# A change to a kernel

A Trainium2 kernel in raw Bass. Each change is traced through the code before it is run; then its result is given, and at the end why.

## The inputs

From the reference program:

~~~python
D_MODEL = 1024
BATCH = 1
SEQ = 512
DEPTH = 2
DEC_BATCH = 1
DEC_SEQ = 32
PAST_LEN = 256
CHUNK = 64
D_MIX = D_MODEL
A_HEADS = 4
A_DV = (D_MIX // 2) // A_HEADS
A_DK = A_DV // 2
A_RANK = 16
A_TAU = 16.0
A_QK = A_HEADS * A_DK
A_VW = A_HEADS * A_DV
B_HEADS = 8
B_HD = (D_MIX // 2) // B_HEADS
B_W = B_HEADS * B_HD
B_LEFT_CHUNKS = 8
B_LEFT = B_LEFT_CHUNKS * CHUNK
REL_CLIP = 128
SPLITS = (A_QK, A_QK, A_VW, A_RANK, A_VW, B_W, B_W, B_W)
N_IN = A_QK + A_QK + A_VW + A_RANK + A_VW + B_W + B_W + B_W
D_FF = 2816
EPS = 1e-6
kernel_name = "hybrid_gla_chunkband_streaming_step"
_drawn_inputs = setup_inputs
def setup_inputs(seed: int = 0) -> dict:
    key = jax.random.key(seed)
    ks = jax.random.split(key, 24)
    nrm = lambda k, shape, scale: jax.random.normal(k, shape, jnp.float32) * scale
    W = min(B_LEFT, PAST_LEN)
    return {
        "x_prompt": nrm(ks[0], (BATCH, SEQ, D_MODEL), 1.0),
        "x_sample": nrm(ks[1], (DEC_BATCH, DEC_SEQ, D_MODEL), 1.0),
        "state_gla": nrm(ks[2], (DEPTH, DEC_BATCH, A_HEADS, A_DK, A_DV), 1.0),
        "cache_k": nrm(ks[3], (DEPTH, DEC_BATCH, W, B_HEADS, B_HD), 1.0),
        "cache_v": nrm(ks[4], (DEPTH, DEC_BATCH, W, B_HEADS, B_HD), 1.0),
        "norm_ffn1": 1.0 + nrm(ks[5], (DEPTH, D_MODEL), 0.02),
        "w_ffn1_gate": nrm(ks[6], (DEPTH, D_MODEL, D_FF), D_MODEL ** -0.5),
        "w_ffn1_up": nrm(ks[7], (DEPTH, D_MODEL, D_FF), D_MODEL ** -0.5),
        "w_ffn1_down": nrm(ks[8], (DEPTH, D_FF, D_MODEL), D_FF ** -0.5),
        "norm_mix": 1.0 + nrm(ks[9], (DEPTH, D_MODEL), 0.02),
        "w_in": nrm(ks[10], (DEPTH, D_MODEL, N_IN), D_MODEL ** -0.5),
        "w_alpha": nrm(ks[11], (DEPTH, A_RANK, A_QK), A_RANK ** -0.5),
        "b_alpha": nrm(ks[12], (DEPTH, A_QK), 0.1),
        "gla_norm": 1.0 + nrm(ks[13], (DEPTH, A_DV), 0.02),
        "attn_bias": nrm(ks[14], (DEPTH, B_HEADS, 2 * REL_CLIP + 1), 0.5),
        "attn_norm": 1.0 + nrm(ks[15], (DEPTH, B_HD), 0.02),
        "w_out": nrm(ks[16], (DEPTH, D_MIX, D_MODEL), D_MIX ** -0.5),
        "norm_ffn2": 1.0 + nrm(ks[17], (DEPTH, D_MODEL), 0.02),
        "w_ffn2_gate": nrm(ks[18], (DEPTH, D_MODEL, D_FF), D_MODEL ** -0.5),
        "w_ffn2_up": nrm(ks[19], (DEPTH, D_MODEL, D_FF), D_MODEL ** -0.5),
        "w_ffn2_down": nrm(ks[20], (DEPTH, D_FF, D_MODEL), D_FF ** -0.5),
        "final_norm": 1.0 + nrm(ks[21], (D_MODEL,), 0.02),
    }
def setup_inputs(seed=0):
    import zlib
    import numpy as np
    out = dict(_drawn_inputs(seed))
    spreads = {}
    factors = {'norm_ffn1': 3.46,
     'gla_norm': 18.368,
     'attn_norm': 11.804,
     'norm_ffn2': 6.444,
     'final_norm': 7.512}
    for name, (base, spread) in spreads.items():
        noise = np.random.default_rng([zlib.crc32(name.encode()), seed]).standard_normal(out[name].shape)
        drawn = base * np.exp(spread * noise) if base else spread * noise
        out[name] = __import__('jax').numpy.asarray(drawn.astype(out[name].dtype))
    for name, factor in factors.items():
        out[name] = (out[name] * factor).astype(out[name].dtype)
    return out
~~~

## The kernel

This version passes the check below. Parts that the changes do not touch are left out, as marked.

~~~python
from contextlib import ExitStack
import concourse.bass as bass
from concourse import mybir
from concourse.alu_op_type import AluOpType as ALU
f32 = mybir.dt.float32
f32r = mybir.dt.float32r
i32 = mybir.dt.int32
ACT = mybir.ActivationFunctionType
AX = mybir.AxisListType
P = 128
DEPTH = 2
D_MODEL = 1024
D_FF = 2816
SEQ, DEC = 512, 32
T = SEQ + DEC
HALF = T // 2
KT = D_MODEL // P
FT = D_FF // P
FINAL_DVE = KT - 2
GROUPS = [(0, 3), (3, 7), (7, 11)]
BLOCKS = FT
SUB = 4 * P
CH = 64
A_HEADS, A_DK, A_DV, RANK = 4, 64, 128, 16
B_HEADS, HD = 8, 64
# ... lines 26 to 28 left out
BAND = 512
# ... lines 30 to 69 left out
PAIRED = [0, 4, 1, 5, 2, 6, 3, 7]
STRAIGHT = list(range(KT))
EVENS, ODDS = [0, 2, 4, 6], [1, 3, 5, 7]
EVENS_FIRST = EVENS + ODDS
X_SUMS = DOWN_UNITS + KT + DOWN_UNITS
PRODUCTS = ["a11", "a12", "s1", "s2", "s4", "s3", "a22"]
BANK = {"a11": "A", "a12": "B", "s1": "C", "s2": "A", "s4": "C", "s3": "A", "a22": "D"}
TAKEN = ["a11", "s1", "s2", "a22"]
IN_ORDER = [(p, kk) for p in PRODUCTS for kk in range(4)]
FIRST_THREE = [(p, kk) for p in ("a11", "a12", "s1") for kk in range(3)]
LAST_OF_THREE = [(p, 3) for p in ("a11", "a12", "s1")]
REST = [(p, kk) for p in ("s4", "s3") for kk in range(4)] + [("a22", 3)]
# ... lines 82 to 89 stand in the diff
    layer, no = divmod(f, 2)
    return layer * UNITS + (FFN2 if no else 0) + g * KT + n
def first_block(f, g):
# ... lines 93 to 101 left out
        for g, (i0, i1) in enumerate(GROUPS):
# ... lines 103 to 105 left out
RAW_ORDER = raw_order()
# ... lines 107 to 109 left out
VECTORS = {"g1": (DEPTH + 1) * KT, "gm": DEPTH * KT, "g2": DEPTH * KT, "ggla": DEPTH, "gatt": DEPTH, "balpha": 2 * DEPTH}
class Signal:
    def __init__(self, sem, events):
        self.sem, self.events, self.said = sem, list(events), []
# ... lines 114 to 122 left out
def encoder_step(nc, xT, bias_rev, vectors,
# ... lines 124 to 126 left out
    with ctx:
        def sb(name, shape, dt=f32, scope=ctx):
            return scope.enter_context(nc.sbuf_tensor(name, shape, dt))
        def sem(name):
            return ctx.enter_context(nc.semaphore(name))
# ... lines 132 to 134 left out
        raw = [sb(f"raw{s}", [P, 2 * SUB]) for s in range(2)]
        wh = [sb(f"wh{s}", [P, 2 * SUB], f32r) for s in range(2)]
        wl = [sb(f"wl{s}", [P, 2 * SUB], f32r) for s in range(2)]
        S = sb("S", [P, T])
        sq_acc = sb("sq_acc", [P, T])
        sq_tmp = sb("sq_tmp", [P, T])
        tmp = sb("tmp", [P, 2, T])
        sil = sb("sil", [P, T])
        ones = sb("ones", [P, P])
        ident = sb("ident", [P, P])
        vec = sb("vec", [P, sum(VECTORS.values())])
        first = {name: sum(list(VECTORS.values())[:n]) for n, name in enumerate(VECTORS)}
        g1, gm, g2, ggla, gatt, balpha = (vec[:, first[name]:first[name] + VECTORS[name]] for name in VECTORS)
        eps = sb("eps", [P, 1])
        restart = sb("restart", [P, T])
# ... lines 150 to 157 left out
        with ExitStack() as ffn_scope:
            with ExitStack() as stage_scope:
                zf4 = sb("zf4", [P, 4, 8, HALF], f32, stage_scope)
            hh = sb("hh", [P, KT, T], f32r, ffn_scope)
            hl = sb("hl", [P, KT, T], f32r, ffn_scope)
            zxh = sb("zxh", [P, 3, 4, HALF], f32r, ffn_scope)
            zxl = sb("zxl", [P, 3, 4, HALF], f32r, ffn_scope)
            yh = sb("yh", [P, 2 * SUB], f32r, ffn_scope)
            yl = sb("yl", [P, 2 * SUB], f32r, ffn_scope)
            qh = sb("qh", [P, SUB], f32r, ffn_scope)
            ql = sb("ql", [P, SUB], f32r, ffn_scope)
            raw_y = [sb(f"raw_y{s}", [P, 2, SUB], f32, ffn_scope) for s in range(2)]
            raw_q = [sb(f"raw_q{s}", [P, SUB], f32, ffn_scope) for s in range(2)]
            raw_v = sb("raw_v", [P, 2 * SUB], f32, ffn_scope)
            ev = sb("ev", [P, 2, 2, T], f32, ffn_scope)
            tk = sb("tk", [P, 2, 2, 2, HALF], f32, ffn_scope)
# ... lines 174 to 191 left out
        sc = sb("sc", [P, 4, BAND])
        pt = sb("pt", [P, 4, BAND])
        oB = sb("oB", [P, NTT, 512])
# ... lines 195 to 206 stand in the diff
            return px[(n % 4) // 2][:, n % 2, :]
        def pair(s, side=None):
            return (side or pu)[s][:, :, 0:HALF]
        def sides(f, g):
            return (px, pu) if (g + (f == 2)) % 2 == 0 else (pu, px)
        def block_banks(b):
            f, i = b // BLOCKS, b % BLOCKS // 2
# ... lines 214 to 219 stand in the diff
        def across(banks):
            return banks[:, :, :].rearrange("p a b -> p (a b)")[:, 0:T]
        def quads(half):
            return half[:, 0:4, :].rearrange("p a (b t) -> p (a b) t", b=2)
        def combined(z):
            return z[:, :, :].rearrange("p (c k) (b t) -> p c (k b) t", c=4, b=2)
        def two(row):
            return row.rearrange("p (a b) -> p a b", a=2)
# ... lines 228 to 233 stand in the diff
        skew_stored = sem("skew_stored")
        const_made = sem("const_made")
        ext_made = sem("ext_made")
        raw_loaded = [sem(f"raw_loaded{s}") for s in range(2)]
# ... lines 238 to 240 left out
        evacuated = sem("evacuated")
# ... lines 242 to 246 left out
        rms_ready = sem("rms_ready")
        S_ready = sem("S_ready")
        silu_ready = sem("silu_ready")
        y_loaded = [sem(f"y_loaded{s}") for s in range(2)]
        y_summed = [sem(f"y_summed{s}") for s in range(2)]
        q_loaded = [sem(f"q_loaded{s}") for s in range(2)]
        v_part = sem("v_part")
        v_made = sem("v_made")
        x_hi, y_hi, v_hi, q_hi = sem("x_hi"), sem("y_hi"), sem("v_hi"), sem("q_hi")
        x_lo, y_lo, v_lo, q_lo = sem("x_lo"), sem("y_lo"), sem("v_lo"), sem("q_lo")
        prod_done = sem("prod_done")
        taken = sem("taken")
        quad_made = sem("quad_made")
        scaled = sem("scaled")
        hid_made = sem("hid_made")
        hid_hi = sem("hid_hi")
        hid_ready = sem("hid_ready")
# ... lines 264 to 266 left out
        zb_hi, zb_lo, zt_hi, zt_lo = sem("zb_hi"), sem("zb_lo"), sem("zt_hi"), sem("zt_lo")
# ... lines 268 to 323 left out
            engine.wait_ge(outs, OUTS * (layer + 1))
        def product(b, p):
            return len(PRODUCTS) * b + PRODUCTS.index(p) + 1
# ... lines 327 to 334 stand in the diff
            if kind == "U":
                wait_for(engine, state_made, layer, (u[1], u[2], 1))
            elif u in act_free.at:
# ... lines 338 to 340 left out
        block = ctx.enter_context(nc.Block())
        @block.sync
        def _(sp):
            x_rows = xT.rearrange("(k p) t -> p k t", p=P)
# ... lines 345 to 357 stand in the diff
                    kind, old = RAW_ORDER[n - 2]
                    if kind == "block":
                        sp.wait_ge(x_lo, old + 1)
                        sp.wait_ge(v_made, old + 1)
                    else:
                        sp.wait_ge(lo_ready, old + 3)
                return raw[n % 2], raw_loaded[n % 2]
            def load(U, columns, src):
                buf, loaded = raw_left(("unit", U))
                rows = RANK if columns == 2 * P else P
                sp.dma_start(buf[0:rows, 0:columns], src).then_inc(loaded, 16)
            def block_loads(b, w):
# ... lines 370 to 392 stand in the diff
                        if n == 1 and i1 < BLOCKS // 2:
                            for mat in range(2):
                                side_loads(f * BLOCKS + 2 * i1 + mat, gate_up[layer, i1, mat])
# ... lines 396 to 421 left out
        def _(pool):
# ... lines 423 to 437 left out
            def sums(b, gate_up):
                layer, i, mat = b // (2 * BLOCKS), b % BLOCKS // 2, b % 2
                pool.wait_ge(y_loaded[b % 2], 16 * (b // 2 + 1))
                pool.dma_start(raw_y[b % 2][:, :, :], gate_up[layer, i, mat, 1].rearrange("p (t c) -> p t c", t=2),
                               accum_op=ALU.add).then_inc(y_summed[b % 2], 16)
            def ffn_sums(f, gate_up):
                for n in range(2, BLOCKS):
# ... lines 445 to 452 stand in the diff
            def skews(n0):
                for n in (n0, n0 + 2):
                    l, h = n // B_HEADS, n % B_HEADS
# ... lines 456 to 510 left out
            for m in range(FINAL_DVE, KT):
                pool.wait_ge(gained, m + 1 - FINAL_DVE)
                pool.wait_ge(S_ready, 3 * DEPTH + 1)
                pool.tensor_tensor(x[:, m, :], x[:, m, :], S[:, :], ALU.mult).then_inc(y_ready_pool, 1)
# ... lines 515 to 520 stand in the diff
                for n, (w, z) in enumerate(((unit_hi, hi), (unit_hi, lo), (unit_lo, hi))):
                    for a in range(2):
                        mm = pe.matmul(out[:, a, 0:HALF], w[slot][:, k * P:(k + 1) * P],
# ... lines 524 to 526 left out
            def products(U, slot, k_tiles, hi, lo, before_k=None, order=None, freed=None, out=None):
                pe.wait_ge(lo_ready, U + 3)
                pe.wait_ge(evacuated, U + 1)
                for n, k in enumerate(order or range(k_tiles)):
                    if before_k is not None:
                        before_k(n)
                    mm = k_products(slot, k, hi, lo, n == 0, n == k_tiles - 1, out)
                    if freed and n < k_tiles - 1:
                        mm.then_inc(*z_free.of((freed, k)))
                mm.then_inc(unit_done, 1)
# ... lines 537 to 547 stand in the diff
            def first_unit(U, norm):
                def before_k(k):
                    pe.wait_ge(z_ready, norm // 3 * KT + (k + 1))
                    if k == KT - 2:
                        pe.wait_ge(evacuated, U + 1)
                        stats(norm)
                products(U, 0, KT, zh, zl, before_k)
            weights = {"a11": (wh[0], wl[0], 0), "a12": (wh[0], wl[0], SUB), "s1": (yh, yl, SUB), "s2": (wh[1], wl[1], 0),
                       "s4": (wh[1], wl[1], SUB), "s3": (yh, yl, 0), "a22": (qh, ql, 0)}
            weights_lo = {"a11": x_lo, "s1": y_lo, "s2": v_lo, "a22": q_lo}
            tokens = {"a11": (zxh, zxl, 0), "a12": (zxh, zxl, 1), "s1": (zxh, zxl, 2), "a22": (combined(zh), combined(zl), 0),
# ... lines 559 to 564 stand in the diff
                out = {"A": ad[:, 0, 0:HALF], "B": bc[:, 0, 0:HALF], "C": bc[:, 1, 0:HALF], "D": ad[:, 1, 0:HALF]}
                first = i == 0 and mat == 0
                if any(i == i0 for i0, _ in GROUPS):
                    g = [i0 for i0, _ in GROUPS].index(i)
                    if mat == 1 and down_unit(f, g, 0):
# ... lines 570 to 581 stand in the diff
                            pe.wait_ge(weights_lo[p], b + 1)
                        if p in after_copy:
                            pe.wait_ge(taken, copied(b, after_copy[p]))
                    if first:
                        pe.wait_ge(zb_lo if p in ("a11", "a12", "s1") else zt_lo, 4 * f + kk + 1)
                    lhs = slice(at + kk * P, at + (kk + 1) * P)
                    opens = p in ("a11", "a12", "s1", "a22") and kk == 0
                    for n, (w, z) in enumerate(((w_hi, z_hi), (w_hi, z_lo), (w_lo, z_hi))):
                        mm = pe.matmul(out[BANK[p]], w[:, lhs], z[:, c, kk, :], start=(opens and n == 0),
                                       stop=(kk == 3 and n == 2), skip_group_check=True)
# ... lines 592 to 599 stand in the diff
                tiles = 2 * (i1 - i0)
                U = down_unit(f, g, 0)
                side = sides(f, g)[0]
                pe.wait_ge(quad_made, 2 * (first_block(f, g) + tiles - 2) + 2)
                for lo, hi in ((0, tiles - 2), (tiles - 2, tiles)):
                    for s in range(2):
                        if lo == 0:
                            pe.wait_ge(lo_ready, U + s + 3)
                        for k in range(lo, hi):
                            if s == 0 and k % 2 == 0:
                                pe.wait_ge(hid_ready, f * (BLOCKS // 2) + i0 + k // 2 + 1)
                            mm = k_products(s, k, hh, hl, k == 0, k == tiles - 1, side[s])
                        if hi == tiles:
                            mm.then_inc(unit_done, 1)
                for n in range(2, KT):
                    products(U + n, n % 3, tiles, hh, hl, out=side[n % 2])
# ... lines 616 to 621 stand in the diff
            def use(layer, u):
                n = use_no[u]
# ... lines 624 to 626 left out
            def transposes(layer, u, blocks, rows_in, rows_out):
                out = use(layer, u)
                for n, b in enumerate(blocks):
                    mm = pe.transpose(out[0:rows_out, n * rows_in:(n + 1) * rows_in], b, ident[0:rows_in, 0:rows_in])
                mm.then_inc(*pe_out.of(u))
            pe.wait_ge(const_made, 11)
            for layer in range(0, DEPTH):
                ffn(2 * layer)
                norm = 3 * layer + 1
# ... lines 636 to 642 left out
                for t, dst in ((0, pu[1]), (1, px[0])):
                    for a in range(2):
                        for n, (w, z) in enumerate(((wh, agh), (wh, agl), (wl, agh))):
                            mm = pe.matmul(dst[:, a, 0:HALF], w[1][0:RANK, t * P:(t + 1) * P],
# ... lines 647 to 806 left out
                for half in (EVENS, ODDS):
                    for s in range(2):
# ... lines 809 to 811 left out
                        for k in half:
                            mm = k_products(s, k, zh, zl, k == EVENS[0], k == ODDS[-1])
# ... lines 814 to 821 left out
        def _(act):
# ... lines 823 to 828 left out
            def norm_hi(m, gain, wait):
                wait()
                act.activation(zh[:, m, :], x[:, m, :], ACT.Copy, scale=gain).then_inc(zh_ready, 1)
            def rms_of(norm):
                act.wait_ge(stats_done, norm + 1)
# ... lines 834 to 841 stand in the diff
                    act.wait_ge(sq_step, (norm - 1) * SQ_ADDS + n - 2)
                dst = sq_acc if n == 0 else sil if n % 2 else sq_tmp
                act.activation(dst[:, :], x[:, m, :], ACT.Square).then_inc(sq_made if n == KT - 1 else sq_tile, 1)
# ... lines 845 to 872 stand in the diff
                if f == 0:
                    act.wait_ge(x_loaded[kk], 16)
                else:
# ... lines 876 to 881 stand in the diff
                    if between is not None:
                        between()
                    act.wait_ge(x_summed, x_sum(f // 2 * 3 + f % 2 * 2, 2 * kk + 1))
                else:
                    act.wait_ge(x_loaded[kk + 4], 16)
# ... lines 887 to 889 left out
            def b_split(f, kk):
                act.wait_ge(z_part, 4 * f + kk + 1)
                act.activation(zxh[:, :, kk, :], staged(f, kk)[:, 0:3, :], ACT.Copy).then_inc(zb_hi, 1)
            def t_split(f, kk):
                act.wait_ge(z_made, 2 * (4 * f + kk) + 2)
                act.activation(combined(zh)[:, :, kk, :], staged(f, kk)[:, 3:7, :], ACT.Copy).then_inc(zt_hi, 1)
# ... lines 896 to 900 left out
            def block_end(b):
                if b % 2 == 0:
                    act.wait_ge(scaled, b // 2 + 1)
                    act.activation(ev[:, 0, :, :], ev[:, 0, :, :], ACT.Silu).then_inc(silu_ready, 1)
                else:
                    f, i = b // BLOCKS, b % BLOCKS // 2
                    i0 = max(i0 for i0, _ in GROUPS if i0 <= i)
                    act.wait_ge(hid_made, b // 2 + 1)
                    if i == i0 and f + i:
                        act.wait_ge(unit_done, down_unit(f, [i0 for i0, _ in GROUPS].index(i0), 0) + 2)
# ... lines 911 to 918 stand in the diff
                    if f % 2:
                        t_split(f, 3)
                    square(f // 2 * 3 + f % 2 * 2, KT - 1, PAIRED[-1])
                if after is not None:
                    x_split(after)
# ... lines 924 to 935 stand in the diff
                else:
                    run_split(b, 1)
# ... lines 938 to 940 left out
                if after is not None:
                    q_split(after)
                else:
                    run_split(b, 2)
                    block_end(b)
            def run_split(b, n):
                f = b // BLOCKS
                g = [2 * i1 - 1 for _, i1 in GROUPS].index(b % BLOCKS)
                U, columns = down_unit(f, g, n), 2 * (GROUPS[g][1] - GROUPS[g][0]) * P
                raw_there(act, ("unit", U))
                act.wait_ge(prod_done, product(b, ("a12", "s4", "s3")[n]))
                act.activation(unit_hi[n][:, 0:columns], raw_of(("unit", U))[:, 0:columns], ACT.Copy).then_inc(hi_ready, 1)
            def down(f, g):
# ... lines 954 to 957 left out
                for n in range(KT):
# ... lines 959 to 978 left out
                    elif after is not None and n == 7:
                        v_split(after)
                    if last and f == 3:
# ... lines 982 to 1012 stand in the diff
                U = layer * UNITS
                rms_of(3 * layer + 1)
                split_hi(U + MIX + 2, 0, KT * P)
                act.wait_ge(evacuated, U + MIX + 3)
                act.activation(agh[:, :], agf[:, :], ACT.Copy).then_inc(*act_gate.of("ag_hi"))
# ... lines 1018 to 1149 left out
        def _(dve):
# ... lines 1151 to 1160 left out
            def token_factor(norm):
                dve.wait_ge(rms_ready, 2 * norm + 2)
                dve.reciprocal(S[:, :], S[:, :]).then_inc(S_ready, 1)
                dve.wait_ge(S_ready, norm + 1)
            def square_sum(norm, n):
                dve.wait_ge(sq_tile, (norm - 1) * SQ_TILES + n + 1)
# ... lines 1167 to 1176 stand in the diff
                        square_sum(norm, n - 2)
                    if n < 6 or norm % 3 == 0:
                        square_sum(norm, n - 1)
            def x_split(b):
                dve.wait_ge(x_hi, b + 1)
                n = RAW_POS["block", b]
                dve.tensor_tensor(wl[0][:, :], raw[n % 2][:, :], wh[0][:, :].bitcast(f32), ALU.subtract).then_inc(x_lo, 1)
            def y_split(b):
                dve.wait_ge(y_hi, b + 1)
                dve.tensor_tensor(yl[:, :], raw_y[b % 2][:, :, :].rearrange("p t c -> p (t c)"), yh[:, :].bitcast(f32),
                                  ALU.subtract).then_inc(y_lo, 1)
            def v_split(b):
                dve.wait_ge(v_hi, b + 1)
                dve.tensor_tensor(wl[1][:, :], raw_v[:, :], wh[1][:, :].bitcast(f32), ALU.subtract).then_inc(v_lo, 1)
            def q_split(b):
                dve.wait_ge(q_hi, b + 1)
                dve.tensor_tensor(ql[:, :], raw_q[b % 2][:, :], qh[:, :].bitcast(f32), ALU.subtract).then_inc(q_lo, 1)
# ... lines 1194 to 1200 stand in the diff
                dve.wait_ge(v_part, b + 1)
                dve.tensor_tensor(raw_v[:, SUB:2 * SUB], raw_v[:, 0:SUB], raw[n % 2][:, SUB:2 * SUB],
                                  ALU.add).then_inc(v_made, 1)
# ... lines 1204 to 1206 left out
            def z_first(f, kk):
                zf = staged(f, kk)
                half = [P, 2, HALF]
                dve.wait_ge(z_staged, 2 * (4 * f + kk) + 2)
                dve.tensor_tensor(zf[:, 2:7:4, :], zf[:, 0:6:5, :], zf[:, 7:8, :].to_broadcast(half),
                                  ALU.subtract).then_inc(z_part, 1)
            def z_rest(f, kk):
                zf = staged(f, kk)
                dve.wait_ge(z_part, 4 * f + kk + 1)
                dve.scalar_tensor_tensor(out=zf[:, 4, :], in0=zf[:, 2, :], scalar=-1.0, in1=zf[:, 5, :], op0=ALU.mult,
                                         op1=ALU.subtract).then_inc(z_made, 1)
                dve.wait_ge(z_made, 2 * (4 * f + kk) + 1)
                dve.tensor_tensor(zf[:, 3, :], zf[:, 1, :], zf[:, 4, :], ALU.add).then_inc(z_made, 1)
            def b_split(f, kk):
                dve.wait_ge(zb_hi, 4 * f + kk + 1)
                dve.tensor_tensor(zxl[:, :, kk, :], staged(f, kk)[:, 0:3, :], zxh[:, :, kk, :].bitcast(f32),
                                  ALU.subtract).then_inc(zb_lo, 1)
            def t_split(f, kk):
                dve.wait_ge(zt_hi, 4 * f + kk + 1)
                dve.tensor_tensor(combined(zl)[:, :, kk, :], staged(f, kk)[:, 3:7, :],
                                  combined(zh)[:, :, kk, :].bitcast(f32), ALU.subtract).then_inc(zt_lo, 1)
            def quads(b, half):
                bc, ad = block_banks(b)
                part = tk[:, b % 2, half, :, :]
                dve.wait_ge(taken, copied(b, "a22" if half else "s2"))
                dve.wait_ge(prod_done, product(b, "a22" if half else "s4"))
# ... lines 1233 to 1238 stand in the diff
                                      ALU.mult).then_inc(scaled, 1)
                else:
                    pair = b // 2
                    dve.wait_ge(quad_made, 2 * b + 2)
                    dve.wait_ge(silu_ready, pair + 1)
                    dve.tensor_tensor(ev[:, 1, :, :], ev[:, 0, :, :], ev[:, 1, :, :], ALU.mult).then_inc(hid_made, 1)
            def hidden_lo(b):
                f, i = b // BLOCKS, b % BLOCKS // 2
                at = 2 * (i - max(i0 for i0, _ in GROUPS if i0 <= i))
                dve.wait_ge(hid_hi, b // 2 + 1)
                dve.tensor_tensor(hl[:, at:at + 2, :], ev[:, 1, :, :], hh[:, at:at + 2, :].bitcast(f32),
                                  ALU.subtract).then_inc(hid_ready, 1)
            def block(b, begins, after):
                if after is not None:
                    x_split(after)
                else:
# ... lines 1255 to 1265 stand in the diff
                    y_split(after)
                else:
                    run_split(b, 1)
# ... lines 1269 to 1281 left out
            def down(f, g):
# ... lines 1283 to 1287 left out
                for n, m in enumerate(down_order(f)):
# ... lines 1289 to 1318 left out
                    elif after is not None and n == 7:
                        v_split(after)
                if last and f == 1:
# ... lines 1322 to 1332 stand in the diff
                              ALU.mult).then_inc(ext_made, 1)
# ... lines 1334 to 1362 stand in the diff
                dve.tensor_tensor(two(dst), pair(slot), two(S[:, :]), ALU.mult).then_inc(evacuated, 1)
                split_lo(U + 2, slot, columns)
            for layer in range(0, DEPTH):
# ... lines 1366 to 1491 left out
                        dve.tensor_copy(kend[0:rows, n, :], bank(use_no[("KT", n)])[0:rows, 0:256])\
# ... lines 1493 to 1648 left out
~~~

## The check

Each version is built for the chip and then run in the instruction-level simulator with its race detector on. The run must end, and the outputs must be finite and agree with the reference within bounds. A version can fail by a data race, a semaphore race, a deadlock, NaN or inf, wrong values, a read of memory that it has not written, or a refusal by the build. The simulator fills memory that was never written with NaN and refuses most reads of bytes that still belong to an earlier tile.

## Change 1, to the kernel above

~~~diff
--- before.py
+++ after.py
@@ -82,8 +82,8 @@
 AFTER_MIXER = (FIRST_THREE + [("a22", 0), ("a22", 1)] + LAST_OF_THREE + [("s2", kk) for kk in range(3)] + [("a22", 2), ("s2", 3)]
                + REST)
 AFTER_DOWN = FIRST_THREE + [("a22", kk) for kk in range(3)] + LAST_OF_THREE + [("s2", kk) for kk in range(4)] + REST
-FIRST_ORDER = ([(p, kk) for p in ("a11", "a12", "s1") for kk in range(3)] + [(p, 3) for p in ("a11", "a12", "s1")] + [("s2", kk) for kk in range(3)] + [("a22", kk) for kk in range(3)]
-               + [("s2", 3)] + [(p, kk) for p in ("s4", "s3") for kk in range(4)] + [("a22", 3)])
+FIRST_PAIR = ([(0, 0), (0, 1), (1, 0), (1, 1), (0, 2), (1, 2), (0, 3), (1, 3)]
+              + [(u, kk) for u in (2, 3) for kk in range(4)])
 def down_order(f):
     return PAIRED if f == 1 else STRAIGHT
 def down_unit(f, g, n):
@@ -195,12 +195,16 @@
         nmax = sb("nmax", [P, NTT, B_HEADS])
         rsum = sb("rsum", [P, NTT, B_HEADS])
         rinv = sb("rinv", [P, NTT, B_HEADS])
-        first_squares = [ev[:, 1, n, :] for n in range(2)] + [tk[:, 1, n, :, :].rearrange("p a b -> p (a b)") for n in range(2)]
-        first_squares += [tmp[:, 0, :], tmp[:, 1, :], sil[:, :], sq_tmp[:, :]]
+        first_squares = [tmp[:, 0, :], tmp[:, 1, :], sil[:, :], sq_tmp[:, :], sq_acc[:, :], S[:, :], tmp[:, 1, :], sq_tmp[:, :]]
+        first_sums = [first_squares[n] for n in (0, 2, 4, 5, 6, 7)]
+        first_raw = [raw[0][:, :], raw_y[0][:, :, :].rearrange("p t c -> p (t c)"),
+                     raw[1][:, :], raw_y[1][:, :, :].rearrange("p t c -> p (t c)")]
+        first_hi, first_lo = [wh[0], yh, wh[1], yh], [wl[0], yl, wl[1], yl]
         unit_hi, unit_lo = wh + [yh], wl + [yl]
         squares_out = tmp[:, :, :].rearrange("p a t -> p (a t)")
         pu = [ctx.enter_context(nc.psum_tensor(f"pu{s}", [P, 2, 512], f32)) for s in range(2)]
         px = [ctx.enter_context(nc.psum_tensor(f"px{s}", [P, 2, 512], f32)) for s in range(2)]
+        first_banks = px + pu
         skew = nc.dram_tensor("skew", [DEPTH, B_HEADS, P, BAND], f32, kind="Internal").ap()
         ext_dram = nc.dram_tensor("ext_dram", [DEPTH * B_HEADS, EXT], f32, kind="Internal").ap()
         def bank(n):
@@ -214,6 +218,8 @@
             return sides(f, sum(i >= i0 for i0, _ in GROUPS) - 1)[b % 2]
         def sums_in(norm):
             layer, n = divmod(norm, 3)
+            if norm == 0:
+                return [half[:, 1, 0:HALF] for half in px]
             if n == 1 or norm == 3 * DEPTH:
                 return [px[0][:, a, 0:HALF] for a in range(2)]
             return [half[:, 1, 0:HALF] for half in sides(2 * layer + n // 2, 0)[1]]
@@ -228,6 +234,8 @@
         x_loaded = [sem(f"x_loaded{k}") for k in range(KT)]
         sq_made = sem("sq_made")
         sq_paired = sem("sq_paired")
+        zp_hi, zp_lo = sem("zp_hi"), sem("zp_lo")
+        first_done, first_kept = sem("first_done"), sem("first_kept")
         vec_loaded = sem("vec_loaded")
         ext_loaded = sem("ext_loaded")
         ext_stored = sem("ext_stored")
@@ -327,8 +335,10 @@
         def copied(b, p):
             return len(TAKEN) * b + TAKEN.index(p) + 1
         def staged(f, kk):
-            if f == 2:
+            if f == 2 or f == 0 and kk % 2 == 0:
                 return ev[:, :, :, :].rearrange("p a b (c t) -> p (a b c) t", c=2)
+            if f == 0:
+                return tk[:, :, :, :, :].rearrange("p a b c t -> p (a b c) t")
             return zf4[:, kk, :, :]
         def wait_left(engine, layer, u):
             kind = u[0]
@@ -345,13 +355,14 @@
             sp.dma_start(ext[:, EXT - 2 * REL - 1:EXT], bias_rev).then_inc(ext_loaded, 16)
             sp.dma_start(x[:, 0, :], x_rows[:, 0, :]).then_inc(x_loaded[0], 16)
             sp.dma_start(vec[:, :], vectors).then_inc(vec_loaded, 16)
+            sp.dma_start(raw[0][:, :], gate_up1[0, 0, 0, 0]).then_inc(raw_loaded[0], 16)
             for n, k in enumerate(PAIRED[1:]):
+                sp.dma_start(x[:, k, :], x_rows[:, k, :]).then_inc(x_loaded[k], 16)
                 if n == 1:
-                    sp.dma_start(raw[0][:, :], gate_up1[0, 0, 0, 0]).then_inc(raw_loaded[0], 16)
-                sp.dma_start(x[:, k, :], x_rows[:, k, :]).then_inc(x_loaded[k], 16)
-                if n == 2:
-                    sp.dma_start(raw_y[0][:, :, :], gate_up1[0, 0, 0, :, :, 0:SUB].rearrange("t p c -> p t c"))\
+                    sp.dma_start(raw_y[0][:, :, :], gate_up1[0, 0, 0, 1].rearrange("p (t c) -> p t c", t=2))\
                         .then_inc(y_loaded[0], 16)
+            sp.dma_start(raw[1][:, :], gate_up1[0, 0, 1, 0]).then_inc(raw_loaded[1], 16)
+            sp.dma_start(raw_y[1][:, :, :], gate_up1[0, 0, 1, 1].rearrange("p (t c) -> p t c", t=2)).then_inc(y_loaded[1], 16)
             def raw_left(what):
                 n = RAW_POS[what]
                 if n >= 2:
@@ -370,23 +381,20 @@
                 buf, loaded = raw_left(("block", b))
                 sp.dma_start(buf[:, :], w[0]).then_inc(loaded, 16)
             def side_loads(b, w):
-                if b >= 2:
-                    sp.wait_ge(y_lo, b - 1)
-                    sp.wait_ge(v_made, b - 1)
-                if b:
-                    sp.dma_start(raw_y[b % 2][:, :, :], w[:, :, 0:SUB].rearrange("t p c -> p t c"))\
-                        .then_inc(y_loaded[b % 2], 16)
-                if b >= 2:
-                    sp.wait_ge(q_lo, b - 1)
+                sp.wait_ge(y_lo, b - 1)
+                sp.wait_ge(v_made, b - 1)
+                sp.dma_start(raw_y[b % 2][:, :, :], w[:, :, 0:SUB].rearrange("t p c -> p t c"))\
+                    .then_inc(y_loaded[b % 2], 16)
+                sp.wait_ge(q_lo, b - 1)
                 sp.dma_start(raw_q[b % 2][:, :], w[1][:, SUB:2 * SUB]).then_inc(q_loaded[b % 2], 16)
             def ffn_loads(f, gate_up, down):
                 layer = f // 2
                 for g, (i0, i1) in enumerate(GROUPS):
                     for i in range(i0, i1):
                         for mat in range(2):
-                            if f + i + mat:
+                            if f + i:
                                 block_loads(f * BLOCKS + 2 * i + mat, gate_up[layer, i, mat])
-                            if i > i0 or f + i == 0:
+                            if i > i0:
                                 side_loads(f * BLOCKS + 2 * i + mat, gate_up[layer, i, mat])
                     for n, m in enumerate(down_order(f)):
                         load(down_unit(f, g, n), 2 * (i1 - i0) * P, down[layer * KT + m][:, 2 * i0 * P:2 * i1 * P])
@@ -445,8 +453,6 @@
                     sums(f * BLOCKS + n, gate_up)
                     if f < 2 and n in (2 * GROUPS[1][0] + 1, 2 * GROUPS[2][0] + 1):
                         skews(f * B_HEADS + (0 if n < 2 * GROUPS[2][0] else 4))
-            for b in range(2):
-                sums(b, gate_up1)
             pool.wait_ge(ext_made, 2)
             pool.dma_start(ext_dram, ext[:, :]).then_inc(ext_stored, 16)
             pool.wait_ge(ext_stored, 16)
@@ -515,6 +521,7 @@
         @block.tensor
         def _(pe):
             pe.sem_inc(unit_done, 2)
+            pe.sem_inc(prod_done, 2 * len(PRODUCTS))
             def k_products(slot, k, hi, lo, first, last, out=None):
                 if out is None:
                     out = pu[slot]
@@ -537,11 +544,13 @@
             def stats(norm):
                 if norm:
                     pe.wait_ge(sq_step, norm * SQ_ADDS)
-                squares = [sq_acc[:, :], sil[:, :]] if norm else first_squares[0::2]
+                squares = [sq_acc[:, :], sil[:, :]] if norm else first_sums
                 for a in range(2):
                     for n, sq in enumerate(squares):
-                        if a == 0 and sq is not squares[0] or norm == 0:
-                            pe.wait_ge(*((sq_made, KT + norm) if norm else (sq_paired, n + 1)))
+                        if norm == 0:
+                            pe.wait_ge(*((sq_paired, n + 1) if n < 2 else (sq_made, n + 3)))
+                        elif a == 0 and sq is not squares[0]:
+                            pe.wait_ge(sq_made, KT + norm)
                         mm = pe.matmul(sums_in(norm)[a], ones[:, :], sq[:, a * HALF:(a + 1) * HALF],
                                        start=(n == 0), stop=(n == len(squares) - 1))
                 mm.then_inc(stats_done, 1)
@@ -559,6 +568,25 @@
                       "s2": (combined(zh), combined(zl), 1), "s4": (combined(zh), combined(zl), 2),
                       "s3": (combined(zh), combined(zl), 3)}
             after_copy = {"s2": "a11", "s4": "s1", "s3": "s2"}
+            def first_pair():
+                for _ in range(6):
+                    pe.matmul(first_banks[3][:, 1, 0:HALF], ones[:, :], restart[:, 0:HALF], start=True, stop=True)
+                there = [(x_lo, 1), (y_lo, 1), (x_lo, 2), (y_lo, 2)]
+                for u, kk in FIRST_PAIR:
+                    if kk == 0:
+                        pe.wait_ge(*there[u])
+                    if u == 0:
+                        pe.wait_ge(zp_lo, 2 * kk + 2)
+                    for k in (kk, kk + 4):
+                        for n, (w, z) in enumerate(((first_hi[u], hh), (first_hi[u], hl), (first_lo[u], hh))):
+                            for a in range(2):
+                                mm = pe.matmul(first_banks[u][:, a, 0:HALF], w[:, k * P:(k + 1) * P],
+                                               z[:, k, a * HALF:(a + 1) * HALF],
+                                               start=(k == 0 and n == 0), stop=(k == KT - 1 and n == 2))
+                    if kk == 3:
+                        mm.then_inc(first_done, 1)
+                pe.wait_ge(first_kept, 2)
+                stats(0)
             def block(f, i, mat):
                 b = f * BLOCKS + 2 * i + mat
                 bc, ad = block_banks(b)
@@ -570,12 +598,20 @@
                         pe.wait_ge(evacuated, down_unit(f, g, 0) + 2)
                     elif mat == 0 and b:
                         pe.wait_ge(quad_made, 2 * (b - 1) + 2)
-                elif b >= 2:
+                elif b < 4:
+                    pe.wait_ge(first_kept, 2 * (b - 2) + 2)
+                else:
                     pe.wait_ge(quad_made, 2 * (b - 2) + 2)
-                for p, kk in (FIRST_ORDER, AFTER_MIXER, AFTER_DOWN, AFTER_MIXER)[f] if first else IN_ORDER:
+                for p, kk in (AFTER_DOWN if f == 2 else AFTER_MIXER) if first else IN_ORDER:
                     w_hi, w_lo, at = weights[p]
                     z_hi, z_lo, c = tokens[p]
                     if kk == 0:
+                        if b == 2 and p == "a11":
+                            pe.wait_ge(zb_lo, 4)
+                        elif b == 2 and p == "s1":
+                            pe.wait_ge(rms_ready, 2)
+                        elif b == 2 and p == "s2":
+                            pe.wait_ge(zt_lo, 4)
                         if i == 0 and mat == 1 and p == "s1":
                             pe.wait_ge(rms_ready, 2 * (f // 2 * 3 + f % 2 * 2) + 2)
                         if p in weights_lo:
@@ -592,8 +628,7 @@
                     if kk == 3:
                         mm.then_inc(prod_done, 1)
                         if first and p == "s3":
-                            if f:
-                                pe.wait_ge(evacuated, down_unit(f, 0, 0) + 2)
+                            pe.wait_ge(evacuated, down_unit(f, 0, 0) + 2)
                             stats(f // 2 * 3 + f % 2 * 2)
             def down(f, g):
                 i0, i1 = GROUPS[g]
@@ -616,6 +651,9 @@
             def ffn(f):
                 for g, (i0, i1) in enumerate(GROUPS):
                     for i in range(i0, i1):
+                        if f + i == 0:
+                            first_pair()
+                            continue
                         for mat in range(2):
                             block(f, i, mat)
                     down(f, g)
@@ -834,8 +872,6 @@
                 for a, sums in enumerate(sums_in(norm)):
                     act.activation(S[:, a * HALF:(a + 1) * HALF], sums, ACT.Sqrt, bias=eps[:, :],
                                    scale=1.0 / D_MODEL).then_inc(rms_ready, 1)
-            def first_square(k):
-                act.activation(first_squares[k], x[:, k, :], ACT.Square).then_inc(sq_made, 1)
             def square(norm, n, m):
                 act.wait_ge(x_summed, x_sum(norm, n))
                 if n >= 3:
@@ -845,28 +881,34 @@
             def x_split(b):
                 n = RAW_POS["block", b]
                 raw_there(act, ("block", b))
-                if n and RAW_ORDER[n - 1][0] == "block":
+                if b == 2:
+                    act.wait_ge(first_done, 1)
+                elif RAW_ORDER[n - 1][0] == "block":
                     act.wait_ge(prod_done, product(b - 1, "a12"))
-                elif n:
+                else:
                     act.wait_ge(unit_done, RAW_ORDER[n - 2][1] + 3)
                 act.activation(wh[0][:, :], raw[n % 2][:, :], ACT.Copy).then_inc(x_hi, 1)
             def v_split(b):
                 n = RAW_POS["block", b]
-                if n and RAW_ORDER[n - 1][0] == "block":
+                if b == 2:
+                    act.wait_ge(first_done, 3)
+                elif RAW_ORDER[n - 1][0] == "block":
                     act.wait_ge(prod_done, product(b - 1, "s4"))
-                elif n:
+                else:
                     act.wait_ge(unit_done, RAW_ORDER[n - 1][1] + 3)
                 act.wait_ge(v_made, b + 1)
                 act.activation(wh[1][:, :], raw_v[:, :], ACT.Copy).then_inc(v_hi, 1)
             def y_split(b):
-                if b:
+                if b == 2:
+                    act.wait_ge(first_done, 4)
+                else:
                     act.wait_ge(prod_done, product(b - 1, "s3"))
-                act.wait_ge(y_summed[b % 2], 16 * (b // 2 + 1))
+                act.wait_ge(y_summed[b % 2], 16 * (b // 2))
                 act.activation(yh[:, :], raw_y[b % 2][:, :, :].rearrange("p t c -> p (t c)"), ACT.Copy).then_inc(y_hi, 1)
             def q_split(b):
-                if b:
+                if b > 2:
                     act.wait_ge(prod_done, product(b - 1, "a22"))
-                act.wait_ge(q_loaded[b % 2], 16 * (b // 2 + 1))
+                act.wait_ge(q_loaded[b % 2], 16 * (b // 2))
                 act.activation(qh[:, :], raw_q[b % 2][:, :], ACT.Copy).then_inc(q_hi, 1)
             def stage(f, kk, gain, between=None):
                 zf = staged(f, kk)
@@ -876,6 +918,8 @@
                     act.wait_ge(x_summed, x_sum(f // 2 * 3 + f % 2 * 2, 2 * kk))
                 if f == 2 and kk:
                     act.wait_ge(zt_lo, 4 * f + kk)
+                elif f == 0 and kk >= 2:
+                    act.wait_ge(zt_lo, kk - 1)
                 act.activation(zf[:, 0:8:7, :], two(x[:, kk, :]), ACT.Copy, scale=gain(kk)).then_inc(z_staged, 1)
                 if f:
                     square(f // 2 * 3 + f % 2 * 2, 2 * kk, kk)
@@ -911,8 +955,10 @@
                     act.activation(hh[:, 2 * (i - i0):2 * (i - i0) + 2, :], ev[:, 1, :, :], ACT.Copy).then_inc(hid_hi, 1)
             def block(b, begins, after):
                 part = tk[:, b % 2, :, :, :]
-                if b >= 2:
-                    act.wait_ge(quad_made, 2 * (b - 2) + 2)
+                act.wait_ge(quad_made, 2 * (b - 2) + 2)
+                if b == 2:
+                    rms_of(0)
+                    act.wait_ge(zt_lo, 4)
                 copy_out(b, "a11", part[:, 0, 0, :])
                 if b and b % BLOCKS == 0:
                     f = b // BLOCKS
@@ -924,12 +970,11 @@
                 else:
                     run_split(b, 0)
                 copy_out(b, "s1", part[:, 1, 1, :])
-                if b == 0:
-                    for k in range(4, KT):
-                        first_square(k)
                 copy_out(b, "s2", part[:, 0, 1, :])
+                if b == 3:
+                    block_end(1)
                 if not begins:
-                    block_end(b - 1)
+                    block_end(b - 1 if b > 2 else 0)
                 if after is not None:
                     v_split(after)
                     y_split(after)
@@ -982,31 +1027,71 @@
                         square(3 * DEPTH, n, n)
             def ffn(f):
                 for g, (i0, i1) in enumerate(GROUPS):
-                    for b in range(f * BLOCKS + 2 * i0, f * BLOCKS + 2 * i1):
+                    for b in range(max(f * BLOCKS + 2 * i0, 2), f * BLOCKS + 2 * i1):
                         block(b, b == f * BLOCKS + 2 * i0, b + 1 if b + 1 < f * BLOCKS + 2 * i1 else None)
                     down(f, g)
             act.wait_ge(vec_loaded, 16)
             gain = lambda m: g1[:, m:m + 1]
+            def first_square(k):
+                if k >= 6:
+                    act.wait_ge(sq_paired, k - 5)
+                act.activation(first_squares[k], x[:, k, :], ACT.Square).then_inc(sq_made, 1)
+            def plain_hi(k):
+                act.wait_ge(x_loaded[k], 16)
+                act.activation(hh[:, k, :], x[:, k, :], ACT.Copy, scale=gain(k)).then_inc(zp_hi, 1)
+            def first_split(u):
+                act.wait_ge(raw_loaded[u // 2] if u % 2 == 0 else y_loaded[u // 2], 16)
+                if u == 3:
+                    act.wait_ge(first_done, 2)
+                act.activation(first_hi[u][:, :], first_raw[u], ACT.Copy).then_inc(y_hi if u % 2 else x_hi, 1)
+            def first_copy(u):
+                act.wait_ge(first_done, u + 1)
+                if u == 0:
+                    act.wait_ge(zt_lo, 3)
+                act.activation(two(ev[:, u // 2, u % 2, :]), first_banks[u][:, :, 0:HALF], ACT.Copy).then_inc(first_kept, 1)
+            act.sem_inc(v_hi, 2)
+            act.sem_inc(q_hi, 2)
+            act.sem_inc(taken, 2 * len(TAKEN))
+            plain_hi(0)
+            plain_hi(4)
+            first_split(0)
+            plain_hi(1)
+            plain_hi(5)
+            first_split(1)
             stage(0, 0, gain)
+            plain_hi(2)
+            plain_hi(6)
             stage(0, 1, gain)
+            plain_hi(3)
+            plain_hi(7)
+            first_split(2)
             b_split(0, 0)
-            x_split(0)
+            t_split(0, 0)
             b_split(0, 1)
+            t_split(0, 1)
+            first_split(3)
+            x_split(2)
             stage(0, 2, gain)
-            t_split(0, 0)
+            first_square(0)
+            first_square(1)
             stage(0, 3, gain)
-            b_split(0, 2)
-            t_split(0, 1)
-            b_split(0, 3)
-            first_square(0)
-            y_split(0)
-            first_square(1)
-            t_split(0, 2)
             first_square(2)
             first_square(3)
-            v_split(0)
+            b_split(0, 2)
+            t_split(0, 2)
+            b_split(0, 3)
             t_split(0, 3)
-            q_split(0)
+            first_square(4)
+            first_square(5)
+            first_copy(0)
+            first_copy(1)
+            first_square(6)
+            first_square(7)
+            v_split(2)
+            q_split(2)
+            first_copy(2)
+            first_copy(3)
+            y_split(2)
             act.wait_ge(const_made, 11)
             for layer in range(0, DEPTH):
                 ffn(2 * layer)
@@ -1167,10 +1252,6 @@
                 if n > 1:
                     dve.wait_ge(sq_step, (norm - 1) * SQ_ADDS + n - 1)
                 dve.tensor_tensor(sq_acc[:, :], sq_acc[:, :], (sil if n % 2 else sq_tmp)[:, :], ALU.add).then_inc(sq_step, 1)
-            def first_pair_sum(j):
-                dve.wait_ge(sq_made, 2 * j + 2)
-                dve.tensor_tensor(first_squares[2 * j], first_squares[2 * j], first_squares[2 * j + 1], ALU.add)\
-                    .then_inc(sq_paired, 1)
             def pair_sums(norm, n):
                 if n in (2, 4, 6):
                     if n > 2:
@@ -1194,7 +1275,7 @@
             def v_sums(b):
                 n = RAW_POS["block", b]
                 raw_there(dve, ("block", b))
-                dve.wait_ge(y_summed[b % 2], 16 * (b // 2 + 1))
+                dve.wait_ge(y_summed[b % 2], 16 * (b // 2))
                 if b:
                     dve.wait_ge(v_lo, b)
                 dve.tensor_tensor(raw_v[:, 0:SUB], raw_y[b % 2][:, 1, :], raw[n % 2][:, 0:SUB], ALU.add).then_inc(v_part, 1)
@@ -1233,6 +1314,8 @@
                 src = ad[:, 0:1, 0:HALF].to_broadcast([P, 2, HALF]) if half else bc[:, :, 0:HALF]
                 dve.tensor_tensor(two(ev[:, b % 2, half, :]), part, src, ALU.subtract if half else ALU.add).then_inc(quad_made, 1)
             def block_end(b):
+                if b < 2:
+                    dve.wait_ge(first_kept, 2 * b + 2)
                 if b % 2 == 0:
                     dve.wait_ge(quad_made, 2 * b + 2)
                     dve.tensor_tensor(ev[:, 0, :, :], ev[:, 0, :, :], S[:, :].unsqueeze(1).to_broadcast([P, 2, T]),
@@ -1255,11 +1338,15 @@
                     run_split(b, 0)
                 if after is not None:
                     v_sums(after)
-                if b == 0:
-                    first_pair_sum(2)
-                    first_pair_sum(3)
+                if b == 2:
+                    token_factor(0)
+                    block_end(0)
+                    block_end(1)
+                    dve.wait_ge(hid_made, 1)
                 quads(b, 0)
-                if not begins and b % 2 == 0:
+                if b == 3:
+                    hidden_lo(1)
+                elif not begins and b % 2 == 0 and b > 2:
                     hidden_lo(b - 1)
                 if after is not None:
                     v_split(after)
@@ -1322,11 +1409,16 @@
                     square_sum(3, KT - 2)
             def ffn(f):
                 for g, (i0, i1) in enumerate(GROUPS):
-                    for b in range(f * BLOCKS + 2 * i0, f * BLOCKS + 2 * i1):
+                    for b in range(max(f * BLOCKS + 2 * i0, 2), f * BLOCKS + 2 * i1):
                         block(b, b == f * BLOCKS + 2 * i0, b + 1 if b + 1 < f * BLOCKS + 2 * i1 else None)
                     down(f, g)
             dve.sem_inc(lo_ready, 2)
             dve.sem_inc(evacuated, 2)
+            dve.sem_inc(v_part, 2)
+            dve.sem_inc(v_made, 2)
+            dve.sem_inc(v_lo, 2)
+            dve.sem_inc(q_lo, 2)
+            dve.sem_inc(quad_made, 4)
             dve.wait_ge(ext_loaded, 16)
             far = EXT - 2 * REL - 1
             dve.tensor_scalar(ext[:, 0:far], ext[:, far:far + 1].to_broadcast([DEPTH * B_HEADS, far]), HD ** 0.5, None,
@@ -1334,29 +1426,54 @@
             dve.wait_ge(ext_made, 1)
             dve.tensor_scalar(ext[:, far:EXT], ext[:, far:EXT], HD ** 0.5, None, ALU.mult).then_inc(ext_made, 1)
             dve.wait_ge(vec_loaded, 16)
+            def plain_lo(n):
+                k = PAIRED[n]
+                dve.wait_ge(zp_hi, n + 1)
+                dve.scalar_tensor_tensor(out=hl[:, k, :], in0=x[:, k, :], scalar=g1[:, k:k + 1],
+                                         in1=hh[:, k, :].bitcast(f32), op0=ALU.mult, op1=ALU.subtract).then_inc(zp_lo, 1)
+            def first_split(u):
+                dve.wait_ge(y_hi if u % 2 else x_hi, u // 2 + 1)
+                dve.tensor_tensor(first_lo[u][:, :], first_raw[u], first_hi[u][:, :].bitcast(f32), ALU.subtract)\
+                    .then_inc(y_lo if u % 2 else x_lo, 1)
+            def first_pair_sum(j):
+                dve.wait_ge(sq_made, 2 * j + 2)
+                dve.tensor_tensor(first_squares[2 * j], first_squares[2 * j], first_squares[2 * j + 1], ALU.add)\
+                    .then_inc(sq_paired, 1)
+            plain_lo(0)
+            plain_lo(1)
+            first_split(0)
+            plain_lo(2)
+            plain_lo(3)
+            first_split(1)
             z_first(0, 0)
+            plain_lo(4)
+            plain_lo(5)
+            z_rest(0, 0)
             z_first(0, 1)
-            z_rest(0, 0)
+            plain_lo(6)
+            plain_lo(7)
+            first_split(2)
+            z_rest(0, 1)
             b_split(0, 0)
-            x_split(0)
+            t_split(0, 0)
             b_split(0, 1)
+            t_split(0, 1)
+            first_split(3)
+            x_split(2)
             z_first(0, 2)
-            z_rest(0, 1)
+            z_rest(0, 2)
+            first_pair_sum(0)
+            z_first(0, 3)
+            z_rest(0, 3)
             b_split(0, 2)
-            z_first(0, 3)
-            z_rest(0, 2)
+            t_split(0, 2)
+            first_pair_sum(1)
             b_split(0, 3)
-            z_rest(0, 3)
-            t_split(0, 0)
-            y_split(0)
-            v_sums(0)
-            t_split(0, 1)
-            t_split(0, 2)
-            v_split(0)
             t_split(0, 3)
-            q_split(0)
-            first_pair_sum(0)
-            first_pair_sum(1)
+            v_sums(2)
+            v_split(2)
+            q_split(2)
+            y_split(2)
             dve.wait_ge(const_made, 11)
             def project(U, slot, dst, columns):
                 dve.wait_ge(unit_done, U + 3)
~~~

### Trace

1. The hunks, in order.
   - FIRST_ORDER becomes FIRST_PAIR.
   - `first_squares` moves from ev/tk to tmp, sil, sq_tmp, sq_acc, S. New lists: `first_sums`, `first_raw`, `first_hi`, `first_lo`, `first_banks`.
   - `sums_in(0)` becomes px[0], px[1] row 1.
   - New semaphores: zp_hi, zp_lo, first_done, first_kept.
   - `staged(0, kk)` uses ev (even kk) or tk (odd kk).
   - SP loads blocks 0 and 1 as full weights into raw and raw_y.
   - Pool drops `sums(0)`, `sums(1)`.
   - PE presets prod_done by 14 and adds `first_pair`; `stats(0)` takes six squares.
   - ACT and DVE skip blocks 0 and 1, with new prologues and presets.

2. Loads. `raw[0]` gets `gate_up1[0,0,0,0]`, and `raw_y[0]` gets `[0,0,0,1]` reshaped `p (t c)`, t=2, c=512: [128, 1024], matching `[P, 2, SUB]`. The x loads are k=0, then 4,1,5,2,6,3,7, each once. The semaphores read 16 for raw_loaded[0], raw_loaded[1], y_loaded[0] and y_loaded[1]. Block 2 is next: `raw_left(("block", 2))`, n=2, RAW_ORDER[0] = block 0, waits `x_lo >= 1` and `v_made >= 1`. v_made is preset to 2. x_lo 1 comes from DVE `first_split(0)`, the last reader of raw[0]. ACT's read precedes it through x_hi. Closed.

3. Side loads. `side_loads(2)` waits `y_lo >= 1`, `v_made >= 1`, `q_lo >= 1`. y_lo 1 is DVE `first_split(1)`, the reader of raw_y[0]. For b=3, y_lo >= 2 is `first_split(3)`, the reader of raw_y[1]. y_loaded[0] goes to 32 for b=2, and Pool `sums(2)` waits 16*(1+1)=32. y_summed[0] then reads 16, and the consumers changed to `16 * (b // 2)` = 16. q_loaded[0] is 16 for b=2: `16 * 1`. raw_loaded[0] for block 2 is awaited by the unchanged `raw_there`, whose count is by n (lines left out), giving 32 at n=2. Consistent. Are b=2,3 loaded in the `i > i0` branch? GROUPS[0]=(0,3), i=1: yes. A 2-D `w[:, :, 0:SUB]` load writes both parts, as before.

4. Are x_lo counts preserved? `first_split(0)` and `(2)` give 1, 2; `x_split(2)` gives 3 = b+1. y_lo likewise. v_hi, q_hi, v_lo, q_lo, v_part, v_made are preset to 2. taken is preset to 8 = 4*2, prod_done 14, quad_made 4 = 2*2. quad_made 2 per block: block 2 `quads` gives 5 and 6. Consistent.

5. Presets and waits: can a preset from one engine and an increment from another leave a wait ambiguous? v_hi is raised only by ACT. The presets precede on the same engine that later increments. `prod_done` is PE on PE. quad_made is raised by DVE; `pe.wait_ge(quad_made, ...)` is then above the preset. Same queue, so ordered.

6. Is y_hi or x_hi mixed? ACT order: first_split(0) x_hi=1, first_split(1) y_hi=1, first_split(2) x_hi=2, first_split(3) y_hi=2. DVE waits u//2+1. Closed. `first_split(3)` overwrites yh, read by PE u=1 and by DVE `first_split(1)`: ACT waits `first_done >= 2`. first_done 2 is the second kk==3 in FIRST_PAIR: (0,3) then (1,3), so u=1 done. That PE work also waited on y_lo 1, so DVE's read is past. DVE's write to yl waits y_hi 2. Closed.

7. Does first_done 1,2 deadlock? PE u=0 kk needs zp_lo 2kk+2 ≤ 8. ACT issues all eight plain_hi before first_split(3). plain_lo(n) uses PAIRED[n] = 0,4,1,5,2,6,3,7, and ACT order is 0,4,1,5,2,6,3,7. So zp_hi n+1 matches. The DVE prologue does all plain_lo before first_split(3). ACT `b_split(0,0)` waits z_part 1, `t_split(0,0)` waits z_made 2, `b_split(0,1)` z_part 2, `t_split(0,1)` z_made 4. DVE does z_first(0,0), z_rest(0,0), z_first(0,1), plain_lo(6,7), first_split(2), z_rest(0,1), b_split. first_split(2) waits x_hi 2, which ACT gives before b_split. Closed.

8. wh[0] for `x_split(2)`: ACT waits first_done 1 (u=0 reads wh[0], wl[0]). It needs raw block 2 loaded, waiting x_lo 1. wl[0] is written by DVE after x_hi 3. u=0 done. Closed. `combined(zh)` and hh are distinct tensors, and hh is first rewritten for hidden units later.

9. z staging: stage(0,2) writes ev and waits `zt_lo >= 1`, which covers t_split(0,0) on DVE, the last reader of ev kk=0; is b_split(0,0) earlier on DVE? Yes, but completion of an earlier DVE instruction is inferred from a later one's semaphore; ACT/DVE queues are strict FIFO per the Trainium skill. ACT's own reads of ev by b_split/t_split(0,0) are covered through zt_hi, zb_hi. stage(0,3) waits zt_lo 2. DVE z_first(0,2) waits z_staged 6. Order with DVE: t_split(0,0) precedes first_split(3) on DVE, no cycle. z_made for kk: 2*(4f+kk)+1 in order 0,1,2,3. Fine.

10. Squares. first_square(0..5) write tmp0, tmp1, sil, sq_tmp, sq_acc, S. first_pair_sum(0) waits sq_made 2 and sums tmp0+=tmp1; pair 1 waits 4 and sums sil+=sq_tmp. first_square(6) writes tmp[:,1], waiting sq_paired 1; 7 writes sq_tmp, waiting sq_paired 2. first_sums indices 0,2,4,5,6,7: stats waits sq_paired 1,2 for n<2, then sq_made n+3 = 5,6,7,8. Matches. x for each k is loaded: ACT's x_loaded waits passed in plain_hi.

11. Does the S square survive until stats reads? rms_of(0) writes S on ACT in block(2) after stats_done 1. Fine. tmp, sq_tmp next users come later than stats.

12. Copies. first_copy(0) writes ev[:, 0, 0, :], waiting first_done 1 and zt_lo 3 (ev's kk=2 users). ev[:,0,1], ev[:,1,0], ev[:,1,1] follow on ACT, after zt_lo 3 was seen. first_banks = px0, px1, pu0, pu1. tk kk=3 remains live until zt_lo 4; ACT block(2) waits zt_lo 4 before `copy_out` to part = tk[:, 0]. Closed. `first_kept` reads 4 in all.

13. PE stats(0) waits first_kept 2, since px rows 1 hold u=0, 1. Banks px0/px1 row 1 are written after. Do the stats need PE to be ahead of ACT? ACT first_copy(2) needs first_done 3, which precedes stats on PE. Then y_split(2) waits first_done 4. Closed.

14. PE block 2 (i=1, mat 0): `b < 4`, waits first_kept 2; banks by `sides(0,0)`=(px,pu), so is `side[b % 2]` at b=2 px or pu? block_banks returns `sides(f, g)[b % 2]`, so px: bc and ad are px[0], px[1] in some order. sums_in(0) holds row 1 of both: banks C and D. "s1" is C and a22 is D; s1 waits rms_ready 2 before opening. Order of IN_ORDER: a11, a12, s1, so A and B (row 0) open earlier, s1 after rms read; a22 last. ACT rms_of(0) in block(2) waits stats_done 1; no PE cycle, as stats precede. A deadlock question: rms_of(0) precedes copy_out a11, fine. b=3 uses pu, waits first_kept 4. Closed.

15. Tokens: b=2 a11 waits zb_lo 4, s2 waits zt_lo 4. Block 3 follows. `first` is false at b=2,3 for f=0. The old z waits go with `first`, replaced here.

16. DVE block(2): `token_factor(0)` waits rms_ready 2, then block_end(0) waits first_kept 2, quad_made 2 (preset), writes ev[:,0] scaled 1. block_end(1) waits first_kept 4, `quad_made, 4` preset, `silu_ready, 1`. ACT silu runs in block(2): `block_end(0)` after copy_out s2 (begins False since 2 != 0). Does copy_out s2 of block 2 need DVE? PE s2 needs a11 taken (ACT), v_lo 3, made in the DVE prologue. ACT before it runs x_split(3) between: needs prod_done a12 of block 2, raw 3. PE s1 needs y_lo 3, DVE prologue. Raw block 3 load waits x_lo 2 and v_made 2. So copy_out s2 has no DVE block(2) dependency; DVE x_split(3), v_sums(3) precede in its block, and x_split(3) waits ACT's x_hi 4. ACT x_split(3) precedes its silu. v_sums(3) needs y_summed[1] 16, from SP and Pool. Then v_lo 3 met. Closed.

17. DVE `hid_made 1` then quads(2,0) writes ev[:,0,0], after ev[:,0] was read by block_end(1). But ev[:,1] from pair 0 is read by ACT `block_end(1)`, executed in block 3, and hidden_lo(1) on DVE in block 3 after quads(3,0). quads(3,0) writes `ev[:, b % 2, half, :]` = ev[:, 1, 0, :]! Is ev[:,1] already consumed? In DVE `block(3)`, `quads(b, 0)` is issued before `if b == 3: hidden_lo(1)`. Here `part = tk`, and `ev[:, 1, 0, :]` overwrites the hidden value that ACT's hid_hi copy and DVE's hidden_lo(1) subtract from. 

18. Test against the old flow: formerly hidden_lo(b-1) came for even b after quads(b,0), which writes ev[:,0], leaving ev[:,1] intact. For b=3 the write is in ev[:,1,0]. Could lines 1229-1233 of `quads` pick another place? The printed last line is `two(ev[:, b % 2, half, :])`, b=3 → index 1. The order in DVE's `block` hunk is `quads(b, 0)` then `if b == 3: hidden_lo(1)`.

19. Does ACT order the hi copy before it? ACT block(3): copy_out a11, s1, s2, then block_end(1). quads(3,0) waits `taken` for s2 of block 3 and prod_done s4. ACT's copy in block_end(1) is issued after the s2 copy. So nothing printed makes quads(3,0) wait for hid_hi 1: hidden_lo's wait comes later. ACT reads ev[:, 1, :, :] for hh while DVE writes ev[:, 1, 0, :]. The hidden lines 1233-1238 hold part of quads; only four of them stand in the diff context (`src`, the write, `block_end`), leaving one unseen line (1233), likely the part add, and x_split/y waits for old blocks would target tk, not ev.

20. Even if ordered, hidden_lo(1) would subtract hh from overwritten data, giving a wrong low part. With the read by ACT unordered against DVE's write, the race detector would meet it at that pair.

21. Forecast: all other counts close. The write of ev[:, 1, 0, :] by quads(3, 0) against the ACT read in block_end(1) is unordered on every schedule, and is met before the wrong values reach an output. A data race is the forecast, with wrong values as the second possibility.

Verdict before the run: it fails with a data race (chance of passing: 7 in 100).

### Result

The version failed with a data race.

~~~text
RaceCondition: Single-core race (core 0)
WRITE(ev) without proper synchronization with prior op READ(ev) which is Activation instruction #60, but this WRITE is only synchronized with Activation instructions through #59.
Prior Instruction I-19110 : ACT Activation wait:S[hid_made]>=1 out=[dt.float32r@hh_set:[[4352, 128], [1, 1088]]] in=[dt.float32@ev_set+1088:[[2176, 128], [1, 1088]], 0, 1, 0] func=ActivationFunctionType.Copy  update:S[hid_hi]++1
Current Instruction I-22745 : DVE TensorTensor wait:S[prod_done]>=26 out=[dt.float32@ev_set+1088:[[2176, 128], [1, 544]]] in=[dt.float32@tk_set+1088:[[2176, 128], [1, 544]], dt.float32@pu0_set:[[1024, 128], [512, 2], [1, 272]]] op=AluOpType.add  update:S[quad_made]++1
~~~

## Trying a fix

Steps 17 to 19 found this: the write waiting `prod_done` >= 26, `product(3, "s4")`, is `quads(3, 0)`; the read raising `hid_hi` is `block_end(1)`. A repair must put `hidden_lo(1)`, with its `hid_hi` wait, and its completion before that write.

~~~diff
--- before.py
+++ after.py
@@ -1344,8 +1344,9 @@
                     block_end(1)
                     dve.wait_ge(hid_made, 1)
-                quads(b, 0)
                 if b == 3:
                     hidden_lo(1)
-                elif not begins and b % 2 == 0 and b > 2:
+                    dve.wait_ge(hid_ready, 1)
+                quads(b, 0)
+                if not begins and b % 2 == 0 and b > 2:
                     hidden_lo(b - 1)
                 if after is not None:
~~~

`hidden_lo(1)` waits for ACT's copy, and `hid_ready` 1 then closes its own read before `quads(3, 0)` writes. The counts stay. A cycle is the new risk: ACT's copy follows the s2 copy of block 3, which needs `v_lo` 4 from `v_split(3)` in DVE's block 2, so none appears. Left-out lines or a fault later in the run may still break it; that is the main doubt. Chance of passing: 79 in 100.

The patched version passed the check.

The run confirms that `hidden_lo(1)` with its wait, placed ahead of `quads(3, 0)`, closes the race and makes no cycle in the simulator; the patched version was not run on a chip. It cures the fault, since the low part is now taken from intact data. The `hid_ready` line was not tested alone.

## Why change 1 failed

The rule is the message's: a write must be synchronized with the prior read. In the kernel before the change, pair 0's `hidden_lo` ran in block 2, whose quads write `ev[:, 0]`, so the values in the other half were consumed first.

A chip would be harmed too: the code makes `hidden_lo(1)` subtract `hh` from overwritten data on every schedule, and the overview page of the Trainium skill calls unsynced concurrent access a real hazard.

The trace in hindsight. Steps 17 to 19 decided it.

Step 3's "2-D `w[:, :, 0:SUB]` load" is false: that slice of w keeps three dimensions.

Step 3's raw_loaded count leaned on `raw_there`, which is not printed. Step 19 is false where it says "only four of them stand in the diff context" and "one unseen line (1233)": all six lines 1233 to 1238 stand in the hunk, 1233 is the `src` line, and `quads` is printed in full. Step 20's wrong low part was not run separately.

To carry over. When a change moves a consumer of a two-slot buffer later, check that the next write of that slot, here `ev[:, b % 2, ...]` at b=3, is still ordered after the delayed reads of every engine, in this kernel by its own wait or by an earlier one on the writing engine.
